# A change to a kernel

A Trainium2 kernel in raw Bass. Each change is traced through the code before it is run; then its result is given, and at the end why.

## The inputs

From the reference program:

~~~python
D_MODEL = 1024
BATCH = 1
SEQ = 128
DEPTH = 2
DEC_BATCH = 1
DEC_SEQ = 512
PAST_LEN = 128
GRID_W = 64
N_EVEN = (DEPTH + 1) // 2
N_ODD = DEPTH // 2
D_MIX = D_MODEL
D_A = D_MIX // 2
H_A = 4
DH_A = D_A // H_A
CHUNK = 128
D_RG = D_MIX // 2
H_RG = 8
BLK_RG = D_RG // H_RG
CONV_W = 4
RG_C = 8.0
HEAD_DIM = 64
N_HEADS = D_MIX // HEAD_DIM
N_KV = 4
GQA = N_HEADS // N_KV
WINDOW = 128
QBLK = 128
ROPE_BASE = 10000.0
D_FF = 4 * D_MODEL
N_MOD = 6
EPS = 1e-6
NEG_INF = -1e30
kernel_name = 'hybrid_dit_gmlp_rglru_swa_step'
~~~

The reference program's inputs, by name, type and shape:

~~~text
x_prompt: float32 [1, 128, 1024]
x_sample: float32 [1, 512, 1024]
c: float32 [1, 1024]
state_rglru: float32 [1, 1, 2, 512]
cache_k: float32 [1, 1, 128, 4, 64]
cache_v: float32 [1, 1, 128, 4, 64]
c_ctx: float32 [1024]
w_mod: float32 [2, 1024, 6144]
b_mod: float32 [2, 6144]
norm_mix_pre: float32 [2, 1024]
norm_mix_post: float32 [2, 1024]
norm_ffn_pre: float32 [2, 1024]
norm_ffn_post: float32 [2, 1024]
w_ffn_in: float32 [2, 1024, 4096]
w_ffn_out: float32 [2, 4096, 1024]
w_in_even: float32 [1, 1024, 2048]
w_out_even: float32 [1, 1024, 1024]
gmlp_norm: float32 [1, 512]
gmlp_ws: float32 [1, 4, 128, 128]
gmlp_bs: float32 [1, 4, 128]
rg_conv_w: float32 [1, 2, 4, 512]
rg_conv_b: float32 [1, 2, 512]
rg_wa: float32 [1, 2, 8, 64, 64]
rg_ba: float32 [1, 2, 512]
rg_wi: float32 [1, 2, 8, 64, 64]
rg_bi: float32 [1, 2, 512]
rg_lambda: float32 [1, 2, 512]
w_qkv: float32 [1, 1024, 1536]
w_out_odd: float32 [1, 1024, 1024]
attn_sink: float32 [1, 16]
~~~

## The kernel

This version passes the check below. Parts that the changes do not touch are left out, as marked.

~~~python
from contextlib import ExitStack
import numpy as np
import concourse.bass as bass
from concourse import mybir
P = 128
D = 1024
KD = D // P
TT = 5
TOK = TT * P
LAT = 4
FF = 4 * D
FC = FF // 512
HD = 64
NKV = 4
N_MOD = 6
RAWN = 2
RING = 6
AS = 6
EPS = 1e-6
G_MIX, G_FFN, CW, CB, BA, BI, LAM, ST, BS, NCOL = 0, 16, 32, 64, 72, 80, 88, 96, 104, 108
def schedule():
    loads, steps = [], []
    n = dict(block=0, a=0, b=0, m=0)
    def load(kind, **spec):
        blocks = 0 if kind == "mod" else 2
        loads.append(dict(kind=kind, first=n["block"], blocks=blocks, m=n["m"], **spec))
        n["block"] += blocks
        return len(loads) - 1
    def step(kind, uses_a=0, uses_b=0, uses_m=0, frees=0, **spec):
        s = dict(kind=kind, a=n["a"], b=n["b"], m=n["m"], split=[], **spec)
        n["a"] += uses_a
        n["b"] += uses_b
        n["m"] += uses_m
        if frees:
            done = n.setdefault("freed", 0)
            s["split"] = list(range(done + RING, done + RING + frees))
            n["freed"] = done + frees
        s["frees"] = frees
        steps.append(s)
        return s
    pend = []
    def flush():
        if pend:
            layer, c, half, k = pend.pop()
            step("modfin", uses_m=1 if c not in (2, 5) else 2, layer=layer, c=c, half=half, n=k)
    cb = [0]
    def mod(layer, c, half):
        flush()
        ld = load("mod", layer=layer, c=c, half=half, kh=0, n=cb[0])
        load("mod", layer=layer, c=c, half=half, kh=1, n=cb[0])
        step("mod", uses_m=1, layer=layer, c=c, half=half, ld=ld, n=cb[0])
        pend.append((layer, c, half, cb[0]))
        cb[0] += 1
    def apair(what, tile, src, col, part=None, ld=None, norm=0):
        if ld is None:
            ld = load("acols", src=src, col=col)
        j = loads[ld]["first"]
        if part == 0:
            return step("A", uses_a=0, what=what, tile=tile, j=j, parts=(0,), fin=False, norm=norm), ld
        return step("A", uses_a=2, frees=2, what=what, tile=tile, j=j, parts=(1,) if part == 1 else (0, 1), fin=True, norm=norm), ld
    def bgroup(what, nb, t, j, ph=None):
        step("B", uses_b=1, frees=4 if t == TT - 1 else 0, what=what, nb=nb, t=t, j=j, ph=ph)
    def bload(src, nb):
        ld = load("bcols", src=src, col=512 * nb, kh=0)
        load("bcols", src=src, col=512 * nb, kh=1)
        return loads[ld]["first"]
    tcount = [0]
    def P_(ph, t, parts=("post", "pre")):
        for part in parts:
            if (part == "post" and ph) or (part == "pre" and ph < 4):
                step(part, ph=ph, t=t, yb=n["b"] - 1)
    def T_(ph, t, cut=True):
        step("T", uses_m=2, ph=ph, t=t, n=tcount[0])
        if cut:
            cut_()
    def cut_():
        of = next(s for s in reversed(steps) if s["kind"] == "T")
        step("cut", ph=of["ph"], t=of["t"], tm=of["m"], n=tcount[0])
        tcount[0] += 1
    def normed(ph, t):
        if t > 1:
            T_(ph, t - 2, cut=False)
        P_(ph, t, ("post",))
        if t > 1:
            cut_()
        P_(ph, t, ("pre",))
    def ffn(layer, fillers):
        fill = list(fillers)
        ph = 1 if layer == 0 else 3
        def tiles(nt, part=None, ld=None):
            return apair("ffn", nt + 32 * layer, ("w1", layer), nt * P, part, ld, ph)[1]
        T_(ph, TT - 2)
        ld = tiles(0, 0)
        T_(ph, TT - 1)
        mod(*fill.pop(0))
        tiles(0, 1, ld)
        tiles(2)
        for c in range(FC):
            if c + 1 < FC:
# ... lines 100 to 112 left out
                        normed(ph + 1, t)
                    else:
                        P_(ph + 1, t)
            if c + 1 < FC:
                tiles(4 * c + 6)
        assert not fill and not pend
    mod(0, 0, 0)
    step("sheet", uses_m=1)
    mod(0, 0, 1)
    P_(0, 0)
    mod(0, 1, 0)
    P_(0, 1)
    P_(0, 2)
    mod(0, 1, 1)
    P_(0, 3)
    P_(0, 4)
    flush()
    steps[-1]["split"] = [0, 1]
    for t in range(TT):
        T_(0, t)
        if t == 4:
            steps[-1]["split"] = [2, 3, 4, 5]
        if t == 3:
            ld = apair("xr", 0, ("w_in",), 1536, 0)[1]
    step("lambda")
    apair("xr", 0, ("w_in",), 1536, 1, ld)
    apair("xr", 2, ("w_in",), 1536 + 256)
    apair("gate", 0, ("w_in",), 1024)
    for d in (0, 1):
        step("rg", uses_a=2, tile=0, d=d)
    step("root", tile=0)
    apair("gate", 2, ("w_in",), 1024 + 256)
    halves = [(1, 0), (1, 1), None, (2, 0), (2, 1), None, (3, 0), (3, 1)]
    fill = [(0, 3, 0), (0, 3, 1), (0, 4, 0), (0, 4, 1)]
    for what, nb in (("v", 1), ("u", 0)):
# ... lines 148 to 164 left out
    for nb in (0, 1):
# ... lines 166 to 179 left out
    for nb in (2, 0, 1):
# ... lines 181 to 196 left out
    def unit(kind, i, **uses):
        step(kind, n=i, g=units[i][0], t=units[i][1], **uses)
# ... lines 199 to 211 left out
    for nb in (0, 1):
# ... lines 213 to 232 left out
def key_tiles(t):
    if t == 0:
        return [0]
    return [TT] + list(range(max(1, t - 1), min(LAT, t + 1) + 1))
def key_slot(k):
    return {0: 0, TT: 1}.get(k, k + 1)
def mask_start(t):
    return 0 if t < 2 else 3 * P
def pv_steps(n):
    return sum(len(key_tiles(t)) for t in range(TT) for _ in range(NKV) if t * NKV + _ < n)
def hybrid_step(nc, A):
    f32, f32r, bf16 = mybir.dt.float32, mybir.dt.float32r, mybir.dt.bfloat16
    ALU, ACT, AX = mybir.AluOpType, mybir.ActivationFunctionType, mybir.AxisListType
    LOADS, STEPS = schedule()
    ctx = ExitStack()
    with ctx:
        def sb(name, shape, dt=f32):
            return ctx.enter_context(nc.sbuf_tensor(name, shape, dt))
        def alias(name, shape, dt=f32):
            with nc.sbuf_tensor(name, shape, dt) as t:
                return t
        def sem(name):
            return ctx.enter_context(nc.semaphore(name))
        X = sb("X", [P, TT, D])
        EARLY_H = alias("EARLY_H", [P, 4, 2048])
        HH = sb("HH", [P, KD, TOK], f32r)
        HL = sb("HL", [P, KD, TOK], f32r)
        WH = sb("WH", [P, RING, 1024], f32r)
        WL = sb("WL", [P, RING, 1024], f32r)
        RAW = sb("RAW", [P, RAWN, 2048])
        MX = alias("MX", [P, 2 * AS * TOK])
        AH = sb("AH", [P, AS, TOK], f32r)
        AL = sb("AL", [P, AS, TOK], f32r)
        ACC = sb("ACC", [P, TT, D])
        GG = sb("GG", [P, 4, D])
        QS = alias("QS", [P, 2, 512], f32r)
        HF = sb("HF", [P, KD, P])
        PART = sb("PART", [P, 512])
        BMR = sb("BMR", [1, 512])
        IDN = sb("IDN", [P, P])
        SEL = sb("SEL", [P, 2, P])
        CC = sb("CC", [P, 2, KD])
        CSG = sb("CSG", [P, 2, KD])
        CL = sb("CL", [P, KD, 32])
        MODC = sb("MODC", [P, 2, 4, KD, 2])
        PC = sb("PC", [P, NCOL])
        BC = sb("BC", [P, 2, N_MOD * KD])
        STAT = sb("STAT", [P, TT, 6])
        EPSC = sb("EPSC", [P, 1])
        LG = sb("LG", [P, 4, 8])
        NCL = sb("NCL", [P, 8])
        NS = sb("NS", [P, 8])
        SV = sb("SV", [P, TT, 3])
        AST = sb("AST", [P, 2, 6, 4])
        SINK = sb("SINK", [P, 16])
        PS = ctx.enter_context(nc.psum_tensor("PS", [P, 8, 512], f32))
        PSF = PS[:, :, :].rearrange("p b n -> p (b n)")
        U = ACC[:, :, 0:512]
        V = ACC[:, :, 512:1024]
        XR = MX[:, 0:2560].rearrange("p (j n) -> p j n", j=4)
        GT = MX[:, 2560:5120].rearrange("p (j n) -> p j n", j=4)
        BD = MX[:, 5120:7168].rearrange("p (w d j n) -> p w d j n", w=2, d=2, j=4)
        GMN = MX[:, 7168:7680]
        GGF = GG[:, :, :].rearrange("p v n -> p (v n)")
        RG = [GGF[:, i * TOK:(i + 1) * TOK] for i in range(6)]
        RR, II, TH = RG[0:2], RG[2:4], RG[4:6]
        WST, WSR = HF[:, 0:4, :], HF[:, 4:8, :]
        SHEET, SHEET2 = HF[0:NCOL, 0, :], HF[0:2 * N_MOD * KD, 1, :]
        KH = AH[:, :, :].rearrange("p s n -> p (s n)")[:, 0:3072].rearrange("p (g n) -> p g n", g=NKV)
        KL = AL[:, :, :].rearrange("p s n -> p (s n)")[:, 0:3072].rearrange("p (g n) -> p g n", g=NKV)
        QK2 = GGF[:, 0:512]
        ROPE = GGF[:, 512:1024].rearrange("p (w t n) -> p w t n", w=2, t=LAT)
        KTOK = GGF[:, 1024:2048].rearrange("p (s n) -> p s n", s=4)
        Z = GGF.rearrange("p (u h n) -> p u h n", u=2, h=4)
        XCB = sb("XCB", [P, 2 * TOK])
        XC = [XCB[:, i * TOK:(i + 1) * TOK] for i in range(2)]
        JUNK = XCB[:, 0:D]
        MASK = XCB[:, 0:896]
        PT_LOAD = next(i for i, ld in enumerate(LOADS) if ld.get("src") == ("w_out_odd",)) + 1
        PT = [RAW[:, PT_LOAD % RAWN, 512 * i:512 * i + 512] for i in range(4)]
        def vv(t):
            c = AS * TOK * (t // 3) + 3072 + 256 * (t % 3)
            return MX[:, c:c + 256]
        def k_tok(t):
            return KTOK[:, {0: 0, TT: 1}.get(t, 2 + t % 2), :]
        EARLY = {i: EARLY_H[:, i - RAWN, :] if i < RAWN + 4 else MX[:, 2048 * (i % 2):2048 * (i % 2) + 2048]
                 for i in range(RAWN, RAWN + 6)}
        early_in = [sem(f"early_in{i}") for i in range(6)]
        raw_in = [sem(f"raw_in{i}") for i in range(RAWN)]
        const_in = [sem(f"const_in{i}") for i in range(14)]
        w_hi, w_lo, mod_read = sem("w_hi"), sem("w_lo"), sem("mod_read")
        a_ready = [sem(f"a_ready{i}") for i in range(2)]
        a_free = [sem(f"a_free{i}") for i in range(2)]
        b_ready = [sem(f"b_ready{i}") for i in range(2)]
        b_free = [sem(f"b_free{i}") for i in range(2)]
        m_ready = [sem(f"m_ready{i}") for i in range(2)]
# ... lines 329 to 334 left out
        ysum, xsum, x_new, xn_ready = sem("ysum"), sem("xsum"), sem("x_new"), sem("xn_ready")
# ... lines 336 to 361 left out
        stored = sem("stored")
        def upto(eng, pair, n):
            eng.wait_ge(pair[n % 2], n // 2 + 1)
        def input_ready(eng, n):
            for half in (0, 1):
                eng.wait_ge(h_lo[half], n)
        CHUNK_B = [s["b"] + 1 for s in STEPS if s["kind"] == "G2" and s["t"] == TT - 1]
        PV_M = [s["m"] for s in STEPS if s["kind"] == "PV"]
        KT_M = [s["m"] for s in STEPS if s["kind"] == "kT"][-1]
        GATE_A = [s["a"] + i for s in STEPS if s["kind"] == "A" and s["what"] == "gate" for i in (0, 1)]
        SHEET_M = [s["m"] for s in STEPS if s["kind"] == "sheet"][0]
        GATE_M = [s["m"] for s in STEPS if s["kind"] == "mod" and s["c"] in (2, 5)]
        PART_M = [s["m"] + (s["c"] in (2, 5)) for s in STEPS if s["kind"] == "modfin"]
        MOD_M = [s["m"] for s in STEPS if s["kind"] == "mod"]
        YA_M = [s["m"] for s in STEPS if s["kind"] == "ya"]
        Q_M = [s["m"] for s in STEPS if s["kind"] == "Q"]
        QKV_B = [s["b"] for s in STEPS if s["kind"] == "B" and s["what"] == "qkv"][-1]
        def step_done(eng, s):
            if s["kind"] == "A":
                upto(eng, a_ready, s["a"] + 1)
            elif s["kind"] == "B":
                upto(eng, b_ready, s["b"])
            elif s["kind"] == "G2":
                upto(eng, b_ready, s["b"] + 1)
        def conv(eng, V_, link, d, j):
            if j == 0:
                upto(eng, m_free, SHEET_M)
# ... lines 389 to 402 left out
        def pt_copies(eng, copy, i, who):
            for q, (unit, kt, by, _) in enumerate(PT_TILES):
                if unit == i and by == who:
                    upto(eng, pt_mm, q)
                    if i:
                        upto(eng, m_ready, PV_M[i - 1])
                    copy(PT[kt], PS[:, 4 + q % 2, :]).then_inc(pt_ready[who], 1)
        def w_view(ld, b):
            place = raw(ld)
            k = LOADS[ld]["kind"]
            if k == "acols":
                return place.rearrange("p (k n) -> p k n", k=KD)[:, :, P * b:P * b + P]
            return place[:, 1024 * b:1024 * b + 1024]
        def ring_view(buf, ld, j):
            k = LOADS[ld]["kind"]
            if k == "acols":
                return buf[:, j % RING, :].rearrange("p (k n) -> p k n", k=KD)
            return buf[:, j % RING, :]
        BLOCK_LOAD = {}
        for i, ld in enumerate(LOADS):
            for b in range(ld["blocks"]):
                BLOCK_LOAD[ld["first"] + b] = (i, b)
        def raw_arrived(eng, ld):
            if ld in EARLY:
                eng.wait_ge(early_in[ld - RAWN], 16)
            else:
                eng.wait_ge(raw_in[ld % RAWN], 16 * ((ld - (len(EARLY) if ld >= RAWN else 0)) // RAWN + 1))
        def dram_view(ld):
            k = ld["kind"]
            if k == "mod":
                w = A["w_mod"][ld["layer"]].rearrange("(p k) n -> p k n", k=KD)
                c0 = ld["c"] * D + ld["half"] * 512
                return w[:, 4 * ld["kh"]:4 * ld["kh"] + 4, c0:c0 + 512]
            if k == "w2":
                w = A["w_ffn_out"][ld["layer"]].rearrange("(k p) n -> p k n", p=P)
                k0 = 4 * ld["c"] + 2 * ld["kh"]
                return w[:, k0:k0 + 2, :]
            src = ld["src"]
            w = A["w_ffn_in"][src[1]] if src[0] == "w1" else {
                "w_in": A["w_in_even"], "w_out_even": A["w_out_even"], "w_qkv": A["w_qkv"],
                "w_out_odd": A["w_out_odd"]}[src[0]][0]
            w = w.rearrange("(k p) n -> p k n", p=P)
            if k == "acols":
                return w[:, :, ld["col"]:ld["col"] + 256]
            return w[:, 4 * ld["kh"]:4 * ld["kh"] + 4, ld["col"]:ld["col"] + 512]
        def raw(i):
            return EARLY[i] if i in EARLY else RAW[:, i % RAWN, :]
        def raw_dst(i, ld):
            k = {"mod": 4, "w2": 2, "acols": KD, "bcols": 4}[ld["kind"]]
            return raw(i).rearrange("p (k n) -> p k n", k=k)
        def a_bank(a):
            base = 1024 * (a % 2) + 256
            return PSF[:, base:base + TOK]
        def m_bank(u):
            return PS[:, 6 + u % 2, :]
        def modc(layer, c):
            return MODC[:, layer, {0: 0, 1: 1, 3: 2, 4: 3}[c], :, :]
        block = ctx.enter_context(nc.Block())
        @block.sync
        def _(sp):
            for i, ld in enumerate(LOADS):
                if i in EARLY:
                    sp.dma_start(raw_dst(i, ld), dram_view(ld)).then_inc(early_in[i - RAWN], 16)
                    continue
                if i >= RAWN:
                    old = LOADS[i - RAWN - (len(EARLY) if i < 2 * RAWN + len(EARLY) else 0)]
                    if old["kind"] == "mod" and old["kh"] == 0:
                        sp.wait_ge(mod_read, old["n"] + 1)
                    elif old["kind"] == "mod":
                        upto(sp, m_ready, old["m"])
                    else:
                        sp.wait_ge(w_lo, old["first"] + 2)
                    if i == PT_LOAD + RAWN:
                        upto(sp, m_ready, PV_M[-1])
                sp.dma_start(raw_dst(i, ld), dram_view(ld)).then_inc(raw_in[i % RAWN], 16)
            for t in range(TT):
                sp.wait_ge(x_new, 3 * TT + t + 1)
                dst = A["y_prompt"][0] if t == 0 else A["y_sample"][0, (t - 1) * P:t * P, :]
                sp.dma_start(dst, X[:, t, :]).then_inc(stored, 16)
            sp.wait_ge(stored, 16 * (2 + TT))
            sp.wait_ge(k_out, 16)
        @block.scalar
        def _(act):
            own = [0]
            def link(ins):
                own[0] += 1
                ins.then_inc(act_done, 1)
                act.wait_ge(act_done, own[0])
            xs = A["x_sample"][0].rearrange("(t p) n -> p t n", p=P)
            act.dma_start(CC[:, 0, :], A["c_ctx"].rearrange("(p k) -> p k", k=KD)).then_inc(const_in[3], 16)
            act.dma_start(CC[:, 1, :], A["c"][0].rearrange("(p k) -> p k", k=KD)).then_inc(const_in[4], 16)
            act.dma_start(SHEET, A["sheet"]).then_inc(const_in[2], 16)
            act.dma_start(SHEET2, A["b_mod"].rearrange("l (k n) -> (l k) n", n=P)).then_inc(const_in[10], 16)
            act.dma_start(IDN[:, :], A["ident"]).then_inc(const_in[5], 16)
            act.dma_start(X[:, 0, :], A["x_prompt"][0]).then_inc(const_in[0], 16)
            act.dma_start(X[:, 1:TT, :], xs).then_inc(const_in[1], 16)
            act.wait_ge(const_in[3], 16)
            act.wait_ge(const_in[4], 16)
            nc.scalar.activation(CSG[:, :, :], CC[:, :, :], ACT.Sigmoid).then_inc(csg, 1)
            act.dma_start(SEL[:, :, :], A["sel"]).then_inc(const_in[6], 16)
            act.dma_start(GMN, A["gmlp_norm"].broadcast_to([P, 512])).then_inc(const_in[8], 16)
            act.dma_start(SINK[:, :], A["attn_sink"].broadcast_to([P, 16])).then_inc(const_in[9], 16)
            def split(s):
                for j, freed_by in s["split"]:
                    ld, b = BLOCK_LOAD[j]
                    raw_arrived(act, ld)
                    step_done(act, freed_by)
                    nc.scalar.copy(ring_view(WH, ld, j), w_view(ld, b)).then_inc(w_hi, 1)
            ngate = 0
            for s in STEPS:
                k = s["kind"]
                if k == "mod":
                    if s["c"] in (2, 5):
# ... lines 516 to 518 left out
                        c0 = s["c"] * D + 512 * s["half"]
                        act.dma_start(BMR[:, :], A["b_mod"][s["layer"]:s["layer"] + 1, c0:c0 + 512]).then_inc(bmr_in, 16)
                        half, kind = s["half"], 0 if s["c"] == 2 else 2
                        if s["layer"] == 1:
# ... lines 523 to 531 left out
                if k == "lambda":
# ... lines 533 to 535 left out
                    for w, name in enumerate(("rg_wa", "rg_wi")):
                        for d in (0, 1):
                            for odd in (0, 1):
                                act.dma_start(BD[64 * odd:64 * odd + 64, w, d, :, 64 * odd:64 * odd + 64],
                                              A[name][0, d].rearrange("(j o) i n -> o i j n", o=2)[odd]).then_inc(const_in[7], 16)
                elif k == "post":
                    ph, t = s["ph"], s["t"]
# ... lines 543 to 548 left out
                        .then_inc(ysum, 1)
                elif k == "pre":
                    ph, t = s["ph"], s["t"]
                    if ph:
                        act.wait_ge(x_new, (ph - 1) * TT + t + 1)
                    else:
                        act.wait_ge(const_in[0] if t == 0 else const_in[1], 16)
                        act.wait_ge(consts_made, 3)
                    link(nc.scalar.activation(JUNK, X[:, t, :], ACT.Square, accum_out=STAT[:, t, 3:4]))
                    nc.scalar.activation(STAT[:, t, 4:5], STAT[:, t, 3:4], ACT.Sqrt, scale=1.0 / D, bias=EPSC[:, :])\
                        .then_inc(xsum, 1)
                elif k == "cut":
                    ph, t, n_ = s["ph"], s["t"], s["n"]
                    u, v = s["tm"] + 1, min(s["t"], 1)
                    layer, off = ph // 2, 0 if ph % 2 == 0 else 2
                    if n_:
                        act.wait_ge(h_lo[1], n_)
                    act.wait_ge(mod_done, 2 * ph + 2)
                    act.wait_ge(m_ready[u % 2], u // 2 + 1)
                    for i in range(4):
                        f = 4 + i
# ... lines 570 to 573 left out
                    upto(act, m_free, u - 1)
                    nc.scalar.copy(HH[:, 0:4, cols], HF[:, 0:4, :]).then_inc(h_hi, 1)
                    upto(act, m_free, u)
                    nc.scalar.copy(HH[:, 4:8, cols], HF[:, 4:8, :]).then_inc(h_hi, 1)
                elif k == "A" and s["fin"]:
                    if s["what"] == "xr" and s["tile"] == 2:
                        input_ready(act, TT)
                        act.dma_start(WSR, A["gmlp_ws"][0].rearrange("h p q -> p h q")).then_inc(wst_in, 16)
                    for i in (0, 1):
                        a, tile = s["a"] + i, s["tile"] + i
                        act.wait_ge(a_ready[a % 2], a // 2 + 1)
                        if s["what"] == "xr":
                            nc.scalar.copy(XR[:, tile, :], a_bank(a)).then_inc(a_free[a % 2], 1)
                        elif s["what"] == "gate":
                            nc.scalar.activation(GT[:, tile, :], a_bank(a), ACT.Gelu_apprx_tanh).then_inc(a_free[a % 2], 1)
                        else:
                            if tile:
                                act.wait_ge(sq_ready, tile)
                            nc.scalar.activation(XC[0], a_bank(a), ACT.Relu).then_inc(a_free[a % 2], 1)
                            slot, c = tile % AS, (tile - AS) // 4
                            act.wait_ge(sq_ready, tile + 1)
                            if tile >= AS:
                                upto(act, b_ready, CHUNK_B[c])
                            nc.scalar.copy(AH[:, slot, :], XC[1]).then_inc(a_hi, 1)
                elif k == "rg":
                    j, d = s["tile"], s["d"]
# ... lines 600 to 645 left out
                elif k == "gmlp":
# ... lines 647 to 650 left out
                    for j in range(4):
                        nc.scalar.copy(HH[:, 4 + j, :], GT[:, j, :]).then_inc(mix_hi, 1)
                elif k == "ya":
                    u, t = s["m"], s["t"]
                    act.wait_ge(m_ready[u % 2], u // 2 + 1)
                    nc.scalar.copy(HH[:, 0:4, t * P:t * P + P], m_bank(u).rearrange("p (k n) -> p k n", k=4)).then_inc(mix_hi, 1)
                elif k == "kT":
                    u, c = s["m"], P * key_slot(s["t"])
                    act.wait_ge(m_ready[u % 2], u // 2 + 1)
                    nc.scalar.copy(KH[:, :, c:c + P], m_bank(u).rearrange("p (g n) -> p g n", g=NKV)).then_inc(k_hi, 1)
                elif k == "Q":
                    u, i = s["m"], s["n"]
                    act.wait_ge(m_ready[u % 2], u // 2 + 1)
                    if i == 0:
                        input_ready(act, 3 * TT)
                    if i > 1:
                        act.wait_ge(s_done, 4 * (i - 1))
                    nc.scalar.copy(QS[:, i % 2, :], m_bank(u)).then_inc(q_hi, 1)
                elif k == "kvout":
                    upto(act, b_free, s["group"])
                    act.dma_start(A["new_k"].rearrange("p g d -> p (g d)"), k_tok(0)).then_inc(k_out, 16)
# ... lines 672 to 681 left out
                elif k == "PV":
                    i, g, t = s["n"], s["g"], s["t"]
                    if i == 0:
                        act.wait_ge(w_lo, LOADS[PT_LOAD]["first"] + 2)
                    pt_copies(act, nc.scalar.copy, i, 1)
                    u = s["m"]
# ... lines 688 to 692 left out
        def _(pool):
            for s in STEPS:
                k = s["kind"]
                if k == "root":
                    j = s["tile"]
                    pool.wait_ge(h_ready, 2 * j + 2)
                    upto(pool, a_free, GATE_A[j])
                    nc.gpsimd.tensor_tensor(TH[0], TH[0], TH[1], ALU.add).then_inc(h_sum, 1)
                    pool.wait_ge(h_sum, j + 1)
                    nc.gpsimd.tensor_tensor(GT[:, j, :], GT[:, j, :], TH[0], ALU.mult).then_inc(rg_done, 1)
                elif k == "sums":
                    i, z = s["n"], s["n"] % 2
                    nk = P * len(key_tiles(s["t"]))
                    pool.wait_ge(sum_ready, i + 1)
                    inv = AST[:, z, 5, :].unsqueeze(2).broadcast_to([P, 4, nk])
                    nc.gpsimd.tensor_tensor(Z[:, z, :, 0:nk], Z[:, z, :, 0:nk], inv, ALU.mult).then_inc(p_ready, 1)
                if s["kind"] == "cut":
                    t = s["t"]
                    pool.wait_ge(h_hi, 2 * s["n"] + 2)
                    cols = slice(t * P, t * P + P)
                    nc.gpsimd.tensor_tensor(HL[:, 4:8, cols], HF[:, 4:8, :], HH[:, 4:8, cols].bitcast(f32), ALU.subtract)\
                        .then_inc(h_lo[1], 1)
                for j, _ in s["split"]:
                    ld, b = BLOCK_LOAD[j]
                    pool.wait_ge(w_hi, j + 1)
                    nc.gpsimd.tensor_tensor(ring_view(WL, ld, j), w_view(ld, b), ring_view(WH, ld, j).bitcast(f32),
                                            ALU.subtract).then_inc(w_lo, 1)
        @block.vector
        def _(dve):
            own = [0]
            V_ = nc.vector
            def link(ins):
                own[0] += 1
                ins.then_inc(dve_done, 1)
                dve.wait_ge(dve_done, own[0])
# ... lines 728 to 733 left out
            def scans(d, j):
                seg = lambda lo, hi: slice(lo, hi) if d == 0 else slice(hi - 1, lo - 1 if lo else None, -1)
                link(V_.tensor_tensor_scan(TH[d][:, seg(0, P)], RR[d][:, seg(0, P)], II[d][:, seg(0, P)], 0.0, ALU.mult, ALU.add))
                link(V_.tensor_tensor_scan(TH[d][:, seg(P, TOK)], RR[d][:, seg(P, TOK)], II[d][:, seg(P, TOK)],
                                           PC[:, ST + 4 * d + j:ST + 4 * d + j + 1], ALU.mult, ALU.add))
                end = P - 1 if d == 0 else 0
                V_.tensor_copy(NS[:, 4 * d + j:4 * d + j + 1], TH[d][:, end:end + 1]).then_inc(h_ready, 1)
            def query_remainder(i):
                u = Q_M[i]
                dve.wait_ge(q_hi, i + 1)
                V_.tensor_tensor(QS[64:128, i % 2, :], m_bank(u)[64:128, :], QS[64:128, i % 2, :].bitcast(f32),
                                 ALU.subtract).then_inc(m_free[u % 2], 1)
            def remainder(i):
                u, g, t = PV_M[i], i % NKV, i // NKV
                dve.wait_ge(mix_hi, TT + 4 + i + 1)
                cols = slice(t * P, t * P + P)
                V_.tensor_tensor(HL[:, 2 * g:2 * g + 2, cols], m_bank(u)[:, 0:256].rearrange("p (k n) -> p k n", k=2),
                                 HH[:, 2 * g:2 * g + 2, cols].bitcast(f32), ALU.subtract).then_inc(m_free[u % 2], 1)
            nmod = nchain = nkt = nscale = 0
            fin_g = 0
            for s in STEPS:
# ... lines 755 to 812 left out
                elif k == "post":
# ... lines 814 to 818 left out
                    link(V_.scalar_tensor_tensor(ACC[:, t, :], ACC[:, t, :], STAT[:, t, 2:3], gain, ALU.mult, ALU.mult))
                    V_.tensor_tensor(X[:, t, :], X[:, t, :], ACC[:, t, :], ALU.add).then_inc(x_new, 1)
                elif k == "pre":
                    ph, t = s["ph"], s["t"]
                    dve.wait_ge(xsum, ph * TT + t + 1)
                    link(V_.reciprocal(STAT[:, t, 5:6], STAT[:, t, 4:5]))
                    V_.tensor_scalar(ACC[:, t, :], X[:, t, :], STAT[:, t, 5:6], None, ALU.mult).then_inc(xn_ready, 1)
                elif k == "T":
                    ph, t, u0 = s["ph"], s["t"], s["m"]
                    layer, off = ph // 2, 0 if ph % 2 == 0 else 2
                    v = 0 if t == 0 else 1
                    if s["n"]:
                        dve.wait_ge(h_lo[0], s["n"])
                    dve.wait_ge(m_ready[u0 % 2], u0 // 2 + 1)
                    for f in range(4):
                        ins = V_.tensor_scalar(HF[:, f, :], m_bank(u0)[:, P * f:P * f + P], MODC[:, layer, off + 1, f, v:v + 1],
                                               MODC[:, layer, off, f, v:v + 1], ALU.mult, ALU.add)
                    ins.then_inc(m_free[u0 % 2], 1)
                elif k == "cut":
                    cols = slice(s["t"] * P, s["t"] * P + P)
                    dve.wait_ge(h_hi, 2 * s["n"] + 1)
                    V_.tensor_tensor(HL[:, 0:4, cols], HF[:, 0:4, :], HH[:, 0:4, cols].bitcast(f32), ALU.subtract).then_inc(h_lo[0], 1)
                elif k == "A":
                    if s["what"] == "xr" and s["fin"] and s["tile"] == 2:
# ... lines 843 to 984 left out
        def _(pe):
            MM = nc.tensor.matmul
            TR = nc.tensor.transpose
            def split3(out, w, x, first, last):
                (wh, wl), (xh, xl) = w, x
                MM(out, wh, xh, start=first, stop=False)
                MM(out, wh, xl, start=False, stop=False)
                return MM(out, wl, xh, start=False, stop=last)
            def a_acquire(a):
                if a >= 2:
                    pe.wait_ge(a_free[a % 2], a // 2)
            def b_acquire(b):
                if b >= 2:
                    pe.wait_ge(b_free[b % 2], b // 2)
            def m_acquire(u):
                if u >= 2:
                    pe.wait_ge(m_free[u % 2], u // 2)
            RANGE = ((0, 256), (256, TOK))
            ntiles = ngate = 0
            for s in STEPS:
                k = s["kind"]
                if k == "sheet":
                    pe.wait_ge(const_in[2], 16)
                    pe.wait_ge(const_in[5], 16)
                    u = s["m"]
                    pe.wait_ge(const_in[10], 16)
                    TR(m_bank(u)[:, 0:NCOL], SHEET, IDN[0:NCOL, 0:NCOL])
                    nb = 2 * N_MOD * KD
                    TR(m_bank(u)[:, P:P + nb], SHEET2, IDN[0:nb, 0:nb]).then_inc(m_ready[u % 2], 1)
                elif k == "mod":
                    u = s["m"]
# ... lines 1016 to 1018 left out
                    for kh in (0, 1):
# ... lines 1020 to 1022 left out
                        for kt in range(4):
# ... lines 1024 to 1026 left out
                            if gate:
                                ngate += 1
                                pe.wait_ge(const_in[6], 16)
                                pe.wait_ge(bmr_in, 16 * ngate)
                                MM(PS[0:32, 6 + u % 2, :], SEL[0:1, 0, 0:32], BMR[:, :], start=False, stop=True)
                        if kh == 0:
                            ins.then_inc(mod_read, 1)
                    ins.then_inc(m_ready[u % 2], 1)
                elif k == "modfin":
                    upto(pe, m_free, MOD_M[s["n"]])
                    if s["c"] in (2, 5):
                        for v in (0, 1):
                            u = s["m"] + v
                            m_acquire(u)
                            MM(m_bank(u), SEL[:, v, :], PART[:, :], start=True, stop=True).then_inc(m_ready[u % 2], 1)
                    else:
                        u = s["m"]
                        m_acquire(u)
                        for i in range(4):
                            ins = TR(m_bank(u)[:, P * i:P * i + P], PART[:, P * i:P * i + P], IDN[:, :])
                        ins.then_inc(m_ready[u % 2], 1)
                elif k == "T":
                    ntiles += 1
                    t = s["t"]
                    pe.wait_ge(xn_ready, s["n"] + 1)
                    for q in (0, 1):
                        u = s["m"] + q
                        m_acquire(u)
                        for i in range(4):
                            f = 4 * q + i
                            ins = TR(m_bank(u)[:, P * i:P * i + P], ACC[:, t, P * f:P * f + P], IDN[:, :])
                        ins.then_inc(m_ready[u % 2], 1)
                elif k == "A":
                    for part in s["parts"]:
                        if len(s["parts"]) == 1:
                            input_ready(pe, ntiles if part else TT * s["norm"] + 2)
                    if len(s["parts"]) == 2:
                        input_ready(pe, ntiles)
                    order = [(i, part) for i in (0, 1) for part in s["parts"]]
                    for i, part in order:
                        a, j = s["a"] + i, s["j"] + i
                        if part == s["parts"][0] and 0 in s["parts"]:
                            a_acquire(a)
                            pe.wait_ge(w_lo, j + 1)
                        c0, c1 = RANGE[part]
                        wh = WH[:, j % RING, :].rearrange("p (k n) -> p k n", k=KD)
# ... lines 1073 to 1076 left out
                        if part == 1:
                            ins.then_inc(a_ready[a % 2], 1)
                elif k == "rg":
                    j, d = s["tile"], s["d"]
                    if j == 0 and d == 0:
                        pe.wait_ge(const_in[7], 16 * 8)
                    pe.wait_ge(xc_ready[d], j + 1)
                    for w in (0, 1):
                        a = s["a"] + w
                        a_acquire(a)
                        for c0, c1 in RANGE:
                            ins = MM(a_bank(a)[:, c0:c1], BD[:, w, d, j, :], XC[d][:, c0:c1], start=True, stop=True)
                        ins.then_inc(a_ready[a % 2], 1)
                elif k == "B":
                    b, t, nb, what = s["b"], s["t"], s["nb"], s["what"]
# ... lines 1092 to 1094 left out
                            pe.wait_ge(mix_lo, 4)
                            upto(pe, m_free, YA_M[t])
                        if s["ph"] == 3:
                            upto(pe, m_free, PV_M[-2])
                            upto(pe, m_free, PV_M[-1])
                    elif what == "qkv":
                        input_ready(pe, 2 * TT + (t + 1 if nb == 2 else TT))
                    for kt in range(KD):
                        j = s["j"] + kt // 2
                        if t == 0 and kt % 2 == 0:
                            pe.wait_ge(w_lo, j + 1)
                        cols = slice(512 * (kt % 2), 512 * (kt % 2) + 512)
                        hs = slice(t * P, t * P + P)
# ... lines 1108 to 1110 left out
                elif k == "G2":
                    t = s["t"]
                    if t == 0:
                        pe.wait_ge(a_lo, 32 * s["layer"] + 4 * s["c"] + 4)
                        pe.wait_ge(w_lo, s["j"] + 4)
                    for nh in (0, 1):
                        b = s["b"] + nh
# ... lines 1118 to 1203 left out
                    def transposed(kt):
                        q = base + kt
                        if q >= 2:
                            _, _, by, count = PT_TILES[q - 2]
                            pe.wait_ge(pt_ready[by], count)
                        for h in range(4):
                            ins = TR(PS[:, 4 + q % 2, P * h:P * h + P], Z[:, i % 2, h, P * kt:P * kt + P], IDN[:, :])
                        ins.then_inc(pt_mm[q % 2], 1)
                    def values(kt):
                        _, _, by, count = PT_TILES[base + kt]
                        pe.wait_ge(pt_ready[by], count)
                        pt = PT[kt].rearrange("p (a s n) -> p s a n", a=2, s=2)
                        for par in (0, 1):
                            ins = MM(PS[64 * par:64 * par + 64, 6 + u % 2, 0:256], vv(keys[kt])[:, HD * g:HD * g + HD],
                                     pt[:, par, :, :], start=(kt == 0), stop=(kt == len(keys) - 1))
                        return ins
# ... lines 1220 to 1224 left out
_W = ["x_prompt", "x_sample", "c", "cache_k", "cache_v", "c_ctx", "w_mod", "b_mod", "norm_mix_post", "norm_ffn_post",
# ... lines 1226 to 1239 left out
    row, col = (pos // grid).astype(np.float32)[:, None] * inv, (pos % grid).astype(np.float32)[:, None] * inv
# ... lines 1241 to 1244 left out
def kernel(**inputs):
# ... lines 1246 to 1249 left out
    rows = [inputs[n] for n in ("norm_mix_pre", "norm_ffn_pre", "rg_conv_w", "rg_conv_b", "rg_ba", "rg_bi", "rg_lambda",
                                "state_rglru", "gmlp_bs")]
# ... lines 1252 to 1255 left out
    A = {n: nc.dram_tensor(f"in_{n}", a.shape, mybir.dt.from_np(a.dtype), kind="ExternalInput").ap() for n, a in arrays.items()}
    for n, shape in outs.items():
        A[n] = nc.dram_tensor(f"out_{n}", shape, mybir.dt.float32, kind="ExternalOutput").ap()
# ... lines 1259 to 1264 left out
~~~

## The check

Each version is built for the chip and then run in the instruction-level simulator with its race detector on. The run must end, and the outputs must be finite and agree with the reference within bounds. A version can fail by a data race, a semaphore race, a deadlock, NaN or inf, wrong values, a read of memory that it has not written, or a refusal by the build. The simulator fills memory that was never written with NaN and refuses most reads of bytes that still belong to an earlier tile.

## Change 1, to the kernel above

~~~diff
--- before.py
+++ after.py
@@ -51,13 +51,13 @@
         step("mod", uses_m=1, layer=layer, c=c, half=half, ld=ld, n=cb[0])
         pend.append((layer, c, half, cb[0]))
         cb[0] += 1
-    def apair(what, tile, src, col, part=None, ld=None, norm=0):
+    def apair(what, tile, src, col, part=None, ld=None, norm=0, kh=0):
         if ld is None:
             ld = load("acols", src=src, col=col)
         j = loads[ld]["first"]
         if part == 0:
-            return step("A", uses_a=0, what=what, tile=tile, j=j, parts=(0,), fin=False, norm=norm), ld
-        return step("A", uses_a=2, frees=2, what=what, tile=tile, j=j, parts=(1,) if part == 1 else (0, 1), fin=True, norm=norm), ld
+            return step("A", uses_a=0, what=what, tile=tile, j=j, parts=(0,), fin=False, norm=norm, kh=kh), ld
+        return step("A", uses_a=2, frees=2, what=what, tile=tile, j=j, parts=(1,) if part == 1 else (0, 1), fin=True, norm=norm, kh=kh), ld
     def bgroup(what, nb, t, j, ph=None):
         step("B", uses_b=1, frees=4 if t == TT - 1 else 0, what=what, nb=nb, t=t, j=j, ph=ph)
     def bload(src, nb):
@@ -89,8 +89,8 @@
         ph = 1 if layer == 0 else 3
         def tiles(nt, part=None, ld=None):
             return apair("ffn", nt + 32 * layer, ("w1", layer), nt * P, part, ld, ph)[1]
+        ld = tiles(0, 0)
         T_(ph, TT - 2)
-        ld = tiles(0, 0)
         T_(ph, TT - 1)
         mod(*fill.pop(0))
         tiles(0, 1, ld)
@@ -116,26 +116,29 @@
             if c + 1 < FC:
                 tiles(4 * c + 6)
         assert not fill and not pend
+    for t in range(TT):
+        P_(0, t)
+        step("xt", t=t)
+    step("sheet", uses_m=1)
     mod(0, 0, 0)
-    step("sheet", uses_m=1)
+    mod(0, 1, 0)
+    flush()
+    ld = load("acols", src=("w_in",), col=1536)
+    steps[-1]["split"] = [0]
+    for f in range(4):
+        step("h0", f=f)
+    steps[-1]["split"] = [1]
+    step("A0", i=0, j=0)
     mod(0, 0, 1)
-    P_(0, 0)
-    mod(0, 1, 0)
-    P_(0, 1)
-    P_(0, 2)
     mod(0, 1, 1)
-    P_(0, 3)
-    P_(0, 4)
     flush()
-    steps[-1]["split"] = [0, 1]
-    for t in range(TT):
-        T_(0, t)
-        if t == 4:
-            steps[-1]["split"] = [2, 3, 4, 5]
-        if t == 3:
-            ld = apair("xr", 0, ("w_in",), 1536, 0)[1]
+    step("A0", i=1, j=0)
+    for f in range(4, KD):
+        step("h0", f=f)
+    steps[-1]["split"] = [2, 3]
+    apair("xr", 0, ("w_in",), 1536, None, ld, kh=1)
     step("lambda")
-    apair("xr", 0, ("w_in",), 1536, 1, ld)
+    steps[-1]["split"] = [4, 5]
     apair("xr", 2, ("w_in",), 1536 + 256)
     apair("gate", 0, ("w_in",), 1024)
     for d in (0, 1):
@@ -254,7 +257,7 @@
         def sem(name):
             return ctx.enter_context(nc.semaphore(name))
         X = sb("X", [P, TT, D])
-        EARLY_H = alias("EARLY_H", [P, 4, 2048])
+        EARLY_H = alias("EARLY_H", [P, 2 * KD * TOK])
         HH = sb("HH", [P, KD, TOK], f32r)
         HL = sb("HL", [P, KD, TOK], f32r)
         WH = sb("WH", [P, RING, 1024], f32r)
@@ -309,17 +312,24 @@
         JUNK = XCB[:, 0:D]
         MASK = XCB[:, 0:896]
         PT_LOAD = next(i for i, ld in enumerate(LOADS) if ld.get("src") == ("w_out_odd",)) + 1
-        PT = [RAW[:, PT_LOAD % RAWN, 512 * i:512 * i + 512] for i in range(4)]
+        PT = [RAW[:, (PT_LOAD - 6) % RAWN, 512 * i:512 * i + 512] for i in range(4)]
         def vv(t):
             c = AS * TOK * (t // 3) + 3072 + 256 * (t % 3)
             return MX[:, c:c + 256]
         def k_tok(t):
             return KTOK[:, {0: 0, TT: 1}.get(t, 2 + t % 2), :]
-        EARLY = {i: EARLY_H[:, i - RAWN, :] if i < RAWN + 4 else MX[:, 2048 * (i % 2):2048 * (i % 2) + 2048]
-                 for i in range(RAWN, RAWN + 6)}
-        early_in = [sem(f"early_in{i}") for i in range(6)]
+        HALF_H = KD * TOK // 2
+        EARLY = {2: MX[:, 0:2048], 3: MX[:, 2048:4096],
+                 5: EARLY_H[:, HALF_H:HALF_H + 2048], 6: EARLY_H[:, 3 * HALF_H:3 * HALF_H + 2048],
+                 7: GGF[:, 0:2048], 8: GGF[:, 2048:4096]}
+        RAW_NO = {ld: r for r, ld in enumerate(i for i in range(len(LOADS)) if i not in EARLY)}
+        RAW_LD = sorted(RAW_NO)
+        early_in = {i: sem(f"early_in{i}") for i in EARLY}
         raw_in = [sem(f"raw_in{i}") for i in range(RAWN)]
-        const_in = [sem(f"const_in{i}") for i in range(14)]
+        const_in = [sem(f"const_in{i}") for i in range(11)]
+        x_in = [sem(f"x_in{t}") for t in range(TT)]
+        xt_mm, xt_lo, xt_hi = sem("xt_mm"), sem("xt_lo"), sem("xt_hi")
+        h0_mod, h0_hi, h0_lo = sem("h0_mod"), sem("h0_hi"), sem("h0_lo")
         w_hi, w_lo, mod_read = sem("w_hi"), sem("w_lo"), sem("mod_read")
         a_ready = [sem(f"a_ready{i}") for i in range(2)]
         a_free = [sem(f"a_free{i}") for i in range(2)]
@@ -376,6 +386,10 @@
         YA_M = [s["m"] for s in STEPS if s["kind"] == "ya"]
         Q_M = [s["m"] for s in STEPS if s["kind"] == "Q"]
         QKV_B = [s["b"] for s in STEPS if s["kind"] == "B" and s["what"] == "qkv"][-1]
+        def xt_banks(t):
+            return [PS[:, 2 * (t % 3) + q, :] for q in (0, 1)]
+        def first_h(f):
+            return ACC[:, :, P * f:P * f + P]
         def step_done(eng, s):
             if s["kind"] == "A":
                 upto(eng, a_ready, s["a"] + 1)
@@ -424,9 +438,9 @@
                 BLOCK_LOAD[ld["first"] + b] = (i, b)
         def raw_arrived(eng, ld):
             if ld in EARLY:
-                eng.wait_ge(early_in[ld - RAWN], 16)
+                eng.wait_ge(early_in[ld], 16)
             else:
-                eng.wait_ge(raw_in[ld % RAWN], 16 * ((ld - (len(EARLY) if ld >= RAWN else 0)) // RAWN + 1))
+                eng.wait_ge(raw_in[RAW_NO[ld] % RAWN], 16 * (RAW_NO[ld] // RAWN + 1))
         def dram_view(ld):
             k = ld["kind"]
             if k == "mod":
@@ -446,7 +460,7 @@
                 return w[:, :, ld["col"]:ld["col"] + 256]
             return w[:, 4 * ld["kh"]:4 * ld["kh"] + 4, ld["col"]:ld["col"] + 512]
         def raw(i):
-            return EARLY[i] if i in EARLY else RAW[:, i % RAWN, :]
+            return EARLY[i] if i in EARLY else RAW[:, RAW_NO[i] % RAWN, :]
         def raw_dst(i, ld):
             k = {"mod": 4, "w2": 2, "acols": KD, "bcols": 4}[ld["kind"]]
             return raw(i).rearrange("p (k n) -> p k n", k=k)
@@ -460,12 +474,15 @@
         block = ctx.enter_context(nc.Block())
         @block.sync
         def _(sp):
+            for t in range(TT):
+                rows = A["x_prompt"][0] if t == 0 else A["x_sample"][0, (t - 1) * P:t * P, :]
+                sp.dma_start(X[:, t, :], rows).then_inc(x_in[t], 16)
             for i, ld in enumerate(LOADS):
                 if i in EARLY:
-                    sp.dma_start(raw_dst(i, ld), dram_view(ld)).then_inc(early_in[i - RAWN], 16)
+                    sp.dma_start(raw_dst(i, ld), dram_view(ld)).then_inc(early_in[i], 16)
                     continue
-                if i >= RAWN:
-                    old = LOADS[i - RAWN - (len(EARLY) if i < 2 * RAWN + len(EARLY) else 0)]
+                if RAW_NO[i] >= RAWN:
+                    old = LOADS[RAW_LD[RAW_NO[i] - RAWN]]
                     if old["kind"] == "mod" and old["kh"] == 0:
                         sp.wait_ge(mod_read, old["n"] + 1)
                     elif old["kind"] == "mod":
@@ -474,7 +491,7 @@
                         sp.wait_ge(w_lo, old["first"] + 2)
                     if i == PT_LOAD + RAWN:
                         upto(sp, m_ready, PV_M[-1])
-                sp.dma_start(raw_dst(i, ld), dram_view(ld)).then_inc(raw_in[i % RAWN], 16)
+                sp.dma_start(raw_dst(i, ld), dram_view(ld)).then_inc(raw_in[RAW_NO[i] % RAWN], 16)
             for t in range(TT):
                 sp.wait_ge(x_new, 3 * TT + t + 1)
                 dst = A["y_prompt"][0] if t == 0 else A["y_sample"][0, (t - 1) * P:t * P, :]
@@ -488,14 +505,11 @@
                 own[0] += 1
                 ins.then_inc(act_done, 1)
                 act.wait_ge(act_done, own[0])
-            xs = A["x_sample"][0].rearrange("(t p) n -> p t n", p=P)
             act.dma_start(CC[:, 0, :], A["c_ctx"].rearrange("(p k) -> p k", k=KD)).then_inc(const_in[3], 16)
             act.dma_start(CC[:, 1, :], A["c"][0].rearrange("(p k) -> p k", k=KD)).then_inc(const_in[4], 16)
             act.dma_start(SHEET, A["sheet"]).then_inc(const_in[2], 16)
             act.dma_start(SHEET2, A["b_mod"].rearrange("l (k n) -> (l k) n", n=P)).then_inc(const_in[10], 16)
             act.dma_start(IDN[:, :], A["ident"]).then_inc(const_in[5], 16)
-            act.dma_start(X[:, 0, :], A["x_prompt"][0]).then_inc(const_in[0], 16)
-            act.dma_start(X[:, 1:TT, :], xs).then_inc(const_in[1], 16)
             act.wait_ge(const_in[3], 16)
             act.wait_ge(const_in[4], 16)
             nc.scalar.activation(CSG[:, :, :], CC[:, :, :], ACT.Sigmoid).then_inc(csg, 1)
@@ -552,11 +566,18 @@
                     if ph:
                         act.wait_ge(x_new, (ph - 1) * TT + t + 1)
                     else:
-                        act.wait_ge(const_in[0] if t == 0 else const_in[1], 16)
+                        act.wait_ge(x_in[t], 16)
                         act.wait_ge(consts_made, 3)
                     link(nc.scalar.activation(JUNK, X[:, t, :], ACT.Square, accum_out=STAT[:, t, 3:4]))
                     nc.scalar.activation(STAT[:, t, 4:5], STAT[:, t, 3:4], ACT.Sqrt, scale=1.0 / D, bias=EPSC[:, :])\
                         .then_inc(xsum, 1)
+                elif k == "xt":
+                    act.wait_ge(xt_mm, s["t"] + 1)
+                    nc.scalar.copy(ACC[:, s["t"], 512:1024], xt_banks(s["t"])[1]).then_inc(xt_hi, 1)
+                elif k == "h0":
+                    f = s["f"]
+                    act.wait_ge(h0_mod, f + 1)
+                    nc.scalar.copy(HH[:, f, :].rearrange("p (t n) -> p t n", t=TT), first_h(f)).then_inc(h0_hi, 1)
                 elif k == "cut":
                     ph, t, n_ = s["ph"], s["t"], s["n"]
                     u, v = s["tm"] + 1, min(s["t"], 1)
@@ -577,7 +598,7 @@
                     nc.scalar.copy(HH[:, 4:8, cols], HF[:, 4:8, :]).then_inc(h_hi, 1)
                 elif k == "A" and s["fin"]:
                     if s["what"] == "xr" and s["tile"] == 2:
-                        input_ready(act, TT)
+                        upto(act, m_ready, SHEET_M)
                         act.dma_start(WSR, A["gmlp_ws"][0].rearrange("h p q -> p h q")).then_inc(wst_in, 16)
                     for i in (0, 1):
                         a, tile = s["a"] + i, s["tile"] + i
@@ -662,7 +683,7 @@
                     u, i = s["m"], s["n"]
                     act.wait_ge(m_ready[u % 2], u // 2 + 1)
                     if i == 0:
-                        input_ready(act, 3 * TT)
+                        input_ready(act, 2 * TT)
                     if i > 1:
                         act.wait_ge(s_done, 4 * (i - 1))
                     nc.scalar.copy(QS[:, i % 2, :], m_bank(u)).then_inc(q_hi, 1)
@@ -823,6 +844,20 @@
                     dve.wait_ge(xsum, ph * TT + t + 1)
                     link(V_.reciprocal(STAT[:, t, 5:6], STAT[:, t, 4:5]))
                     V_.tensor_scalar(ACC[:, t, :], X[:, t, :], STAT[:, t, 5:6], None, ALU.mult).then_inc(xn_ready, 1)
+                elif k == "xt":
+                    dve.wait_ge(xt_mm, s["t"] + 1)
+                    V_.tensor_copy(ACC[:, s["t"], 0:512], xt_banks(s["t"])[0]).then_inc(xt_lo, 1)
+                elif k == "h0":
+                    f = s["f"]
+                    dve.wait_ge(xt_lo if f < 4 else xt_hi, TT)
+                    for v, (t0, t1) in enumerate(((0, 1), (1, TT))):
+                        x = ACC[:, t0:t1, P * f:P * f + P]
+                        ins = V_.tensor_scalar(x, x, MODC[:, 0, 1, f, v:v + 1], MODC[:, 0, 0, f, v:v + 1], ALU.mult, ALU.add)
+                    ins.then_inc(h0_mod, 1)
+                    for g in ([f - 1] if f % 4 else []) + ([f] if f % 4 == 3 else []):
+                        dve.wait_ge(h0_hi, g + 1)
+                        V_.tensor_tensor(HL[:, g, :].rearrange("p (t n) -> p t n", t=TT), first_h(g),
+                                         HH[:, g, :].rearrange("p (t n) -> p t n", t=TT).bitcast(f32), ALU.subtract).then_inc(h0_lo, 1)
                 elif k == "T":
                     ph, t, u0 = s["ph"], s["t"], s["m"]
                     layer, off = ph // 2, 0 if ph % 2 == 0 else 2
@@ -1000,6 +1035,15 @@
                 if u >= 2:
                     pe.wait_ge(m_free[u % 2], u // 2)
             RANGE = ((0, 256), (256, TOK))
+            def first_rows(i, j, kts):
+                wh = WH[:, j % RING, :].rearrange("p (k n) -> p k n", k=KD)
+                wl = WL[:, j % RING, :].rearrange("p (k n) -> p k n", k=KD)
+                for kt in kts:
+                    pe.wait_ge(h0_lo, kt + 1)
+                    for c0, c1 in RANGE:
+                        ins = split3(a_bank(i)[:, c0:c1], (wh[:, kt, :], wl[:, kt, :]), (HH[:, kt, c0:c1], HL[:, kt, c0:c1]),
+                                     kt == 0, kt == KD - 1)
+                return ins
             ntiles = ngate = 0
             for s in STEPS:
                 k = s["kind"]
@@ -1045,10 +1089,29 @@
                         for i in range(4):
                             ins = TR(m_bank(u)[:, P * i:P * i + P], PART[:, P * i:P * i + P], IDN[:, :])
                         ins.then_inc(m_ready[u % 2], 1)
+                elif k == "xt":
+                    t = s["t"]
+                    if t == 0:
+                        pe.wait_ge(const_in[5], 16)
+                    pe.wait_ge(xn_ready, t + 1)
+                    if t > 2:
+                        pe.wait_ge(xt_lo, t - 2)
+                        pe.wait_ge(xt_hi, t - 2)
+                    for q in (0, 1):
+                        for i in range(4):
+                            f = 4 * q + i
+                            ins = TR(xt_banks(t)[q][:, P * i:P * i + P], ACC[:, t, P * f:P * f + P], IDN[:, :])
+                    ins.then_inc(xt_mm, 1)
+                elif k == "A0":
+                    i, j = s["i"], s["j"] + s["i"]
+                    pe.wait_ge(xt_lo, TT)
+                    pe.wait_ge(xt_hi, TT)
+                    pe.wait_ge(w_lo, j + 1)
+                    first_rows(i, j, range(0, 4))
                 elif k == "T":
                     ntiles += 1
                     t = s["t"]
-                    pe.wait_ge(xn_ready, s["n"] + 1)
+                    pe.wait_ge(xn_ready, TT + s["n"] + 1)
                     for q in (0, 1):
                         u = s["m"] + q
                         m_acquire(u)
@@ -1059,8 +1122,12 @@
                 elif k == "A":
                     for part in s["parts"]:
                         if len(s["parts"]) == 1:
-                            input_ready(pe, ntiles if part else TT * s["norm"] + 2)
-                    if len(s["parts"]) == 2:
+                            input_ready(pe, ntiles if part else TT * (s["norm"] - 1) + 2)
+                    if s["kh"]:
+                        for i in (0, 1):
+                            first_rows(i, s["j"] + i, range(4, KD)).then_inc(a_ready[(s["a"] + i) % 2], 1)
+                        continue
+                    if len(s["parts"]) == 2 and s["norm"]:
                         input_ready(pe, ntiles)
                     order = [(i, part) for i in (0, 1) for part in s["parts"]]
                     for i, part in order:
@@ -1098,7 +1165,7 @@
                             upto(pe, m_free, PV_M[-2])
                             upto(pe, m_free, PV_M[-1])
                     elif what == "qkv":
-                        input_ready(pe, 2 * TT + (t + 1 if nb == 2 else TT))
+                        input_ready(pe, TT + (t + 1 if nb == 2 else TT))
                     for kt in range(KD):
                         j = s["j"] + kt // 2
                         if t == 0 and kt % 2 == 0:
~~~

### Trace

1. Hunks in order.
- `apair` gains `kh`.
- `ffn` moves `tiles(0, 0)` ahead of `T_(ph, TT - 2)`.
- The prologue is rewritten: `P_(0, t)` plus `xt`, `sheet`, mods in the order 000, 010, 001, 011, eight `h0`, two `A0`, an xr step with `kh=1`, and splits [0], [1], [2,3], [4,5].
- `EARLY_H` grows to 10240 words. `EARLY`, `RAW_NO`, `RAW_LD` and `PT` are renumbered. `const_in` shrinks to 11, and `x_in`, `xt_*`, `h0_*` are new.
- SP loads X first. ACT loses its X loads and gains `xt` and `h0`. WSR waits `m_ready`; Q waits `2 * TT`.
- DVE gains `xt` and `h0`. PE gains `first_rows`, `xt`, `A0` and the `kh` branch, with recounted `xn_ready` and `input_ready`.

2. Load numbers. 000 takes loads 0,1; 010 takes 2,3; the first acols is 4; 001 takes 5,6; 011 takes 7,8; the next acols are 9 and 10. With six early loads, `RAW_NO` gives 0→0, 1→1, 4→2, 9→3, 10→4, 11→5. Load 4 reuses slot 0 and waits `mod_read` 1. Its arrival is `raw_in[0]` at 16*(2//2+1)=32, the second increment there. Load 9 reuses slot 1 after `upto(sp, m_ready, 1)`, the end of mod 000. Load 10 waits `w_lo` 2, load 11 `w_lo` 4. `(PT_LOAD - 6) % RAWN` equals `RAW_NO[PT_LOAD] % RAWN`. The counts agree.

3. Do early areas collide with early writers? `HALF_H` is 2560. Load 5 takes words 2560:4608, HH rows f=4 and up; load 6 takes 7680:9728, HL rows f=4 and up. `h0` 0..3 write only HH and HL words below 2560 of each. `h0` 4 follows modfin 011 on DVE, which needs PE results issued after mod 001's reads, and ACT waits `h0_mod`. Loads 2,3 lie in MX[0:4096]; XR is written only after `a_ready` from later matmuls. BD starts at 5120 and GMN at 7168. Loads 7,8 fill GG, whose printed RG uses follow XR. EARLY_H's 10240 words equal HH plus HL, so it reaches no further.

4. PSUM. `xt_banks` uses 0..5: t=0 gives 0,1; t=2 gives 4,5; t=3 returns to 0,1 after `xt_lo` and `xt_hi` reach 1; t=4 uses 2,3 after both reach 2. DVE reads the even bank and ACT the odd, so those readers do not share a bank. `a_bank(0)` is words 256..896, `a_bank(1)` 1280..1920, in banks 0,1 and 2,3. `A0` waits both counters at 5 before writing. Its ranges fall in separate banks, so the first start flag in one does not clear the other. Between the first `A0` and the `kh=1` step PE writes only banks 6,7 and, in the second `A0`, 2,3, so the open sums survive; the Trainium skill's PSUM page makes clearing per bank and quadrant.

5. The `xt` and `h0` data. DVE and ACT overwrite ACC[:, t] only after `xt_mm`, attached to the last transpose; matmuls complete in program order. Each ACC block then holds features on partitions and tokens on columns, as the per-partition MODC scalars require. `h0` f=0 waits `xt_lo` 5, f=4 waits `xt_hi` 5, covering its ACC reads. At f=3 DVE subtracts g=2 and g=3 after `h0_hi` 3 and 4; at f=7 g=6 and g=7. ACT copies f after `h0_mod` f+1, so nothing circles. PE waits `h0_lo`, which carries the HH write with it. All operands start at partition 0, and no GpSimd operand is in PSUM.

6. Is MODC ordered for `h0` f=0 and f=4? Both directly follow a modfin on DVE, and their ACC waits do not cover that write. The Trainium skill's Vector page says the drain does not make a same-engine read-after-write safe. The DVE modfin lines are left out, so whether they end in `link` cannot be settled. This remains a risk.

7. Counters after phase 0 loses its T steps. `h_lo` now counts cuts from phase 1. `TT * (s["norm"] - 1) + 2` gives 2 for layer 0 and 12 for layer 1, tiles 0 and 1 of that phase. `normed` has issued T 0..2 before `ffn`, so the moved first part needs neither later T. qkv needs 5+t+1 or 10, Q needs 10: phases 1 and 2. `xn_ready` keeps five phase-0 increments, so `TT + n + 1` is right. `cut` starts at phase 1 with `mod_done` 4, and the mod set is unchanged.

8. SHEET_M becomes 0, and `upto(act, m_ready, 0)` is `m_ready[0] >= 1`. WSR lies in HF 4:8 and the sheets in HF 0 and 1, so WSR overwrites no sheet. Printed `const_in` indices stop at 10. X tiles are waited on one by one through `x_in[t]`.

9. Split order. The xr step with `frees=2` gets list [6,7], and `lambda` after it gets [4,5]. Were lists consumed where appended, ACT would copy 0..3, 6, 7, 4, 5. Pool would wait `w_hi` 7 for block 6, then raise `w_lo` to 5 before block 4's remainder, and gate's `w_lo` wait of 5 would pass early. That would be a race on WL.

10. Step 9 assumes the list stays on its step. The consumers read `for j, freed_by in s["split"]`, and `step_done(act, freed_by)` has an A case although ACT's own A step already waits `a_ready`. That pairing is meaningful when a block is split in a later step than the one that freed it. The lines turning integers into pairs are left out. If the list from xr 0 moves to a later A step, the order is 2,3,4,5,6,7 and every count holds. The printed lines do not establish the race.

11. Progress of the prologue. SP blocks at load 4 on `mod_read` 1, which of these loads needs only load 0. Loads 5..8 then go out. ACT's split [0] needs load 4, and `A0` i=0 needs `w_lo` 1. Split [1] follows `h0` 3 and feeds `A0` i=1. No cycle appears.

12. Weighing. No certain fault follows from the printed lines. Open risks are the split order (a race if lists are not deferred) and MODC visibility on DVE. The riskiest new access is `A0` writing banks 0..3 after the transposes, closed by `pe.wait_ge(xt_lo, TT)` and `pe.wait_ge(xt_hi, TT)`. The forecast is a pass, with a data race as the main alternative.

Verdict before the run: it passes the check (chance of passing: 58 in 100).

### Result

The version read memory that it had not written, or went out of bounds.

~~~text
RuntimeError: Attempt to read data for sbuf tensor WL (id: 11) accessed memory that's uninitialized
~~~

## Trying a fix

Step 9 found it. The uninitialised `WL` is likely slot 4, block 4's: `w_lo` reaches 5 through block 6, since `lambda`'s `[4, 5]` follows xr's `[6, 7]`. The repair must issue 4 and 5 first; the last `h0` precedes both, whatever left-out pairing does.

~~~diff
--- before.py
+++ after.py
@@ -136,8 +136,7 @@
     for f in range(4, KD):
         step("h0", f=f)
-    steps[-1]["split"] = [2, 3]
+    steps[-1]["split"] = [2, 3, 4, 5]
     apair("xr", 0, ("w_in",), 1536, None, ld, kh=1)
     step("lambda")
-    steps[-1]["split"] = [4, 5]
     apair("xr", 2, ("w_in",), 1536 + 256)
     apair("gate", 0, ("w_in",), 1024)
~~~

Blocks 0 to 7 are now split in number order, so each `w_lo` count names its block. Blocks 4 and 5 use fresh ring slots, and load 10 waits only for `w_lo` 2, so ACT cannot block the xr matmuls for good. No count or space changes. The risk left is a second, hidden fault, such as the order of `MODC` on DVE before `h0`, or a left-out line; a pass is more likely. Chance of passing: 77 in 100.

The patched version passed the check.

The run bears out step 9's order and cures it: lists in number order fill `WL` in time. It does not test a chip, where the patched version was not run. "whatever left-out pairing does" guesses at lines that are not printed. Given up: blocks 4 and 5 are no longer split behind xr 0's copies and `lambda`. Keeping them there would need [6, 7] listed later still.

## Why change 1 failed

The rule comes from the code: `w_lo` counts splits, so j + 1 means block j only if block j is among the first j + 1 split; for every block, that means number order. Before the change [2, 3, 4, 5] stood on the `cut` step after the last phase-0 T step, ahead of xr 0's finishing step, and that kept the order. A chip lacks the ordering too: gate 0 could multiply stale bytes (not run).

The trace in hindsight. Step 9 held the fault but called the result only a race. The slot had no earlier block, so it is also a first read of unwritten bytes.

Step 10 went wrong by setting it aside: "If the list from xr 0 moves to a later A step". That move was only supposed, from the pairs and the presence of `step_done`. The A case there needs no deferral, and the B and G2 cases serve steps on which ACT may have no other wait. The printed lines show no such move: `s["split"]` is set on the freeing step, and both printed loops take a step's list as it stands. The lines that build the pairs are left out, so it is the failure, and the pass once the lists were in order, that settle it.

Step 12 ranked this among open risks, named `A0`'s bank writes as the riskiest access instead, and still forecast a pass. Step 6's MODC question was left open by the trace; the patch does not touch those lines, and the patched version passed, which does not show how the left-out DVE lines order the write.

To carry over. When a change moves work that is counted by one semaphore, list the order in which every producer visits the items; a wait of j + 1 stands for item j only if item j is among the first j + 1 finished, and such waits on every item need number order.
